# A change to a kernel

A Trainium2 kernel in raw Bass. Each change is traced through the code before it is run; then its result is given, and at the end why.

## The inputs

From the reference program:

~~~python
D_MODEL = 1024
BATCH = 1
SEQ = 1024
DEPTH = 2
DEC_BATCH = 8
DEC_SEQ = 8
PAST_LEN = 1024
PAGE_SIZE = 128
N_A = (DEPTH + 1) // 2
N_C = DEPTH // 2
HD = 64
H_A = (D_MODEL // 2) // HD
KVH = 2
HPG = H_A // KVH
L_CMP = 32
L_SEL = 64
N_SEL = 8
WINDOW = 512
ROPE_THETA = 10000.0
Q_BLOCK = 128
FORCE_BONUS = 1.0e4
NEG_INF = -1.0e30
TINY = 1.0e-30
C_B = D_MODEL // 2
CONV_W = 31
D_C = D_MODEL
POOL_WINDOWS = (2, 4, 8, 16)
N_POOL_GROUPS = 4
G_C = D_C // N_POOL_GROUPS
POOL_HIST = max(POOL_WINDOWS) - 1
D_FF = int(math.ceil(8 * D_MODEL / 3 / 256)) * 256
ALPHA = (2 * DEPTH) ** 0.25
BETA = (8 * DEPTH) ** -0.25
Q_COLS = H_A * HD
KV_COLS = KVH * HD
GATE_COLS = 3 * H_A
IN_A = Q_COLS + 6 * KV_COLS + GATE_COLS + 2 * C_B
OUT_A = Q_COLS + C_B
kernel_name = 'nsa_conformer_pool_deepnorm_step'
~~~

The reference program's inputs, by name, type and shape:

~~~text
x_prompt: float32 [1, 1024, 1024]
x_sample: float32 [8, 8, 1024]
cache_kv: float32 [1, 80, 128, 4, 2, 64]
state_win: float32 [1, 8, 512, 2, 2, 64]
state_conv: float32 [1, 8, 30, 512]
state_pool: float32 [1, 8, 15, 1024]
page_table: int32 [8, 8]
w_in_a: float32 [1, 1024, 2328]
w_cmp_k: float32 [1, 32, 64, 64]
pe_cmp_k: float32 [1, 32, 64]
w_cmp_v: float32 [1, 32, 64, 64]
pe_cmp_v: float32 [1, 32, 64]
conv_w: float32 [1, 31, 512]
conv_b: float32 [1, 512]
conv_ln_g: float32 [1, 512]
conv_ln_b: float32 [1, 512]
w_out_a: float32 [1, 1024, 1024]
w_in_c: float32 [1, 1024, 1024]
w_grp_c: float32 [1, 4, 256, 256]
scale_c: float32 [1, 1024]
w_out_c: float32 [1, 1024, 1024]
ln1_g: float32 [2, 1024]
ln1_b: float32 [2, 1024]
ln2_g: float32 [2, 1024]
ln2_b: float32 [2, 1024]
w1: float32 [2, 1024, 2816]
w3: float32 [2, 1024, 2816]
w2: float32 [2, 2816, 1024]
~~~

## The kernel

This version passes the check below. Parts that the changes do not touch are left out, as marked.

~~~python
from contextlib import ExitStack
import concourse.bass as bass
from concourse import mybir
F32 = mybir.dt.float32
F32R = mybir.dt.float32r
I32 = mybir.dt.int32
ACT = mybir.ActivationFunctionType
ALU = mybir.AluOpType
AX = mybir.AxisListType
P = 128
D = 1024
KT = D // P
NP_TOK = 1024
SB, SS = 8, 8
T = NP_TOK + SB * SS
CH = 364
NCH = 3
TP = CH * NCH
LAST = NP_TOK - 2 * CH
HD, G, R = 64, 2, 4
QT_N = NP_TOK // P
CW = 31
CT = 4
UEP = CW - 1 + NP_TOK
UES = CW - 1 + SS
UEW = UEP + SB * UES
FT = 22
# ... lines 28 to 33 stand in the diff
EPS = 1e-5
SCALE = HD ** -0.5
ALPHA = 4 ** 0.25
# ... lines 37 to 42 left out
IN_ORDER = ["ks", "kw", "gb0", "ga0", "kc", "vc", "vs", "gb1", "ga1", "vw", "gb2", "ga2",
            "q0", "q1", "gb3", "ga3", "q2", "q3", "gl"]
KV_AT = {"kc": 0, "vc": 1, "ks": 2, "vs": 3, "kw": 4, "vw": 5}
N_IN = len(IN_ORDER)
N_FFN = 3 * FT
AT_IN, AT_OUT = 0, N_IN
AT_F0 = AT_OUT + KT
AT_INC = AT_F0 + N_FFN
# ... lines 51 to 54 left out
RING = 3
EARLY = 24
assert N_W % RING == 0 and EARLY % RING == 0
PR_CW, PR_CB, PR_CG, PR_CN = 0, CT * CW, CT * CW + 4, CT * CW + 8
PR_SC = PR_CN + 4
PR_LN = PR_SC + 8
PR_N = PR_LN + 64
# ... lines 62 to 71 left out
SC_N = SC_SIN + NB * (1 + SB) + 3
def build(nc, xT, wst, params, consts, att_c, smp_c, cosT, sinT, pe_t, cw_k, cw_v, hist_c, hist_p, invc,
# ... lines 74 to 76 left out
    def place(name, shape, dt, at):
        return nc.alloc_sbuf_tensor_at(name, shape, dt, offset=at)
    def size(*dims):
        n = 4
        for d in dims:
            n *= d
        return -(-n // 32) * 32
    def region(n):
        at = base[0]
        base[0] += n
        return at
    r_x = region(2 * size(KT, TP))
# ... lines 89 to 93 left out
    XH = place("XH", [P, KT, TP], F32R, r_x)
    XL = place("XL", [P, KT, TP], F32R, r_x + size(KT, TP))
    XHf, XLf = XH[:, :, :].bitcast(F32), XL[:, :, :].bitcast(F32)
    Y = place("Y", [P, KT, TP], F32, r_y)
# ... lines 98 to 101 left out
    CST = place("CST", [P, 3, P], F32, r_c)
    PR = place("PR", [P, PR_N], F32, r_c + size(3 * P))
    ident, ones_d, ones_c = CST[:, 0, :], CST[:, 1, :], CST[:, 2, :]
    QT = place("QT", [P, R, TP], F32, r_y)
    KV4 = place("KV4", [P, 4, TP], F32, r_y + size(R, TP))
    KV2 = place("KV2", [P, 2, TP], F32, r_f)
    CA = place("CA", [P, CT, TP], F32, r_f + size(2, TP))
    r_u = r_f + size(2, TP) + size(CT, TP)
    UE = place("UE", [P, CT, UEW], F32, r_u)
    r_t = r_u + size(CT, UEW)
    COS = place("COS", [P, TP], F32, r_t)
    SIN = place("SIN", [P, TP], F32, r_t + size(TP))
    ROT = place("ROT", [P, TP], F32, r_t + 2 * size(TP))
    SG = place("SG", [P, TP], F32, r_t + 3 * size(TP))
    GT = place("GT", [24, TP], F32, r_t + 3 * size(TP))
    PTAB = place("PTAB", [1, 64], I32, r_t + 4 * size(TP))
# ... lines 118 to 129 stand in the diff
    KVP = [place(f"KVP{i}", [P, 16, 2, P], F32, r_x + i * g_bytes) for i in range(2)]
    KWS = [place(f"KWS{i}", [P, 2, W_HIST], F32, r_x + i * g_bytes + size(16, 256)) for i in range(2)]
# ... lines 132 to 134 left out
    SMC = place("SMC", [P, SC_N], F32, r_x + 2 * g_bytes + size(24, P))
# ... lines 136 to 144 left out
    VBD = scratch("VBD", [P, G, R * HD])
# ... lines 146 to 152 left out
    ST = scratch("ST", [P, 288])
    assert a[0] <= r_t + 3 * size(TP), (a[0], r_t)
    KR = place("KR", [P, 2, NB * (1 + SB)], F32, a[0] - size(288) - size(256) - size(512) - size(1024))
    f = [r_f]
    def ffn_t(name, shape, dt=F32):
        t = place(name, shape, dt, f[0])
        f[0] += size(*shape[1:])
        return t
    HH = ffn_t("HH", [P, 2, TP], F32R)
    HL = ffn_t("HL", [P, 2, TP], F32R)
    HHf = HH[:, :, :].bitcast(F32)
# ... lines 164 to 170 stand in the diff
    SUM = place("SUM", [P, 2, PUW], F32, s_at)
    POUT = place("POUT", [P, KT, 9, PH], F32, s_at + size(2, PUW))
    INV = place("INV", [P, 4, 16], F32, s_at + size(2, PUW) + size(KT, 9, PH))
    assert s_at + size(2, PUW) + size(KT, 9, PH) + 256 <= end
    SQC = place("SQC", [P, CT, CH], F32, pb_at)
    RSC = place("RSC", [P, CH], F32, pb_at + size(CT, CH))
    gsc = nc.dram_tensor("gate_bounce", (SB * SS, 24), F32, kind="Internal").ap()
    with ctx:
        PS = ctx.enter_context(nc.psum_tensor("PS", [P, 8, 512], F32))
        def sem(name):
            return ctx.enter_context(nc.semaphore(name))
        raw_loaded = [sem(f"raw_loaded{i}") for i in range(RING)]
        hi_done, pool_turn = sem("hi_done"), sem("pool_turn")
        w_split = sem("w_split")
        w_free = sem("w_free")
        c_loaded = sem("c_loaded")
# ... lines 187 to 189 left out
        full = {s: sem(f"full_{s}") for s in ("in", "out", "f0", "inc", "grp", "outc", "f1")}
        free = {s: sem(f"free_{s}") for s in ("in", "out", "inc", "grp", "outc")}
        set_free = {s: [sem(f"set_free_{s}_{q}") for q in range(2)] for s in ("f0", "f1")}
# ... lines 193 to 197 left out
        roped = sem("roped")
        gated = sem("gated")
# ... lines 200 to 206 stand in the diff
        job_done = sem("job_done")
        cmp_acc = sem("cmp_acc")
        att_c_loaded = sem("att_c_loaded")
        smp_c_loaded = sem("smp_c_loaded")
# ... lines 211 to 214 left out
        g_out, g_in = sem("g_out"), sem("g_in")
# ... lines 216 to 222 left out
        ms_hi = sem("ms_hi")
        ln_in, ln_mean, ln_cent, ln_sq = sem("ln_in"), sem("ln_mean"), sem("ln_cent"), sem("ln_sq")
# ... lines 225 to 230 stand in the diff
        p_pv, p_mixed = sem("p_pv"), sem("p_mixed")
        p_ot, p_ohi, p_olo = sem("p_ot"), sem("p_ohi"), sem("p_olo")
# ... lines 233 to 237 left out
        y_free = [sem("y_free0"), sem("y_free1")]
# ... lines 239 to 264 left out
        def turns():
# ... lines 266 to 273 left out
            for h in range(2):
                yield [(KR[:, 1, NB * (1 + 4 * h + j):NB * (2 + 4 * h + j)], P, NB) for j in range(4)], \
                    VCS[:, 4 * h:4 * h + 4, :], NB
# ... lines 277 to 282 stand in the diff
            sp.dma_start(PR[:, :], params).then_inc(c_loaded, 16)
            for k in range(KT):
                sp.dma_start(XRAW[:, k, :], xT[k]).then_inc(x_loaded, 16)
            sp.dma_start(COS[:, :], cosT).then_inc(c_loaded, 16)
# ... lines 287 to 291 left out
            def weights(start, n):
                with sp.Fori(0, n // RING) as it:
                    for s in range(RING):
                        sp.wait_ge(w_split, it * RING + start + s + 1)
                        sp.dma_start(RAW[:, s, :], wst[bass.ds(it * RING + start + s, 1), :, :]
                                     .rearrange("a p n -> (a p) n")).then_inc(raw_loaded[s], 16)
            weights(0, EARLY)
# ... lines 299 to 354 stand in the diff
                sp.dma_start(Y[:, k, :], xT[k]).then_inc(x_again, 16)
# ... lines 356 to 369 left out
        def _(pe):
            pe.sem_inc(w_free, RING)
            used = [0]
            def passes(out, w, x, start, stop):
                mm = pe.matmul(out, w[0], x[0], start=start, stop=False)
                if used[0]:
                    mm.then_inc(w_free, used[0])
                    used[0] = 0
                pe.matmul(out, w[1], x[0], start=False, stop=False)
                return pe.matmul(out, w[0], x[1], start=False, stop=stop)
            def weight(s, col):
                return WH[:, s, col:col + P], WL[:, s, col:col + P]
            def tile(n, s, bank_set, st, col=0, ks=range(KT), release=True, chunk_wait=None):
                pe.wait_ge(w_split, n + (1 + RING))
                for c in range(NCH):
                    if chunk_wait:
                        chunk_wait(c)
                    for q, k in enumerate(ks):
                        mm = passes(PS[:, 3 * bank_set + c, 0:CH], weight(s, col + q * P),
                                    (XH[:, k, c * CH:(c + 1) * CH], XL[:, k, c * CH:(c + 1) * CH]),
                                    q == 0, q == len(ks) - 1)
# ... lines 391 to 424 stand in the diff
            def compress(out, w, src):
                for p in range(NB):
# ... lines 427 to 443 stand in the diff
            pe.wait_ge(roped, 6)
            for n, (srcs, _, rows) in enumerate(TURNS):
# ... lines 446 to 462 left out
            for gi in range(4):
# ... lines 464 to 519 left out
                for bb, g, rows, feat, q, at in pairs():
# ... lines 521 to 524 left out
                    mm = pe.matmul(PS[rows, 7, 2 * HD:3 * HD], PTB[0:SS, 0, 4 * P + j:4 * P + j + 32],
                                   VN[:, 0, 2 * gi + bb, feat], start=False, stop=True)
                mm.then_inc(s_pv, 1)
# ... lines 528 to 534 stand in the diff
                feat = slice(g * HD, g * HD + HD)
# ... lines 536 to 603 left out
            pe.wait_ge(p_olo, QT_N)
            pe.wait_ge(p_mixed, 2 * QT_N)
            project("out", AT_OUT, KT)
            def ffn(st, layer, n0):
# ... lines 608 to 620 stand in the diff
                                            (HH[:, q, c * CH:(c + 1) * CH], HL[:, q, c * CH:(c + 1) * CH]),
# ... lines 622 to 628 stand in the diff
                    for q in range(2):
                        hidden(at + (n0 + q), (n0 + 4 + q) % RING, q, it * 2)
# ... lines 631 to 643 stand in the diff
                for m in range(2):
                    pe.wait_ge(free["grp"], 2 * g + m + 1)
                    tile(n, n % RING, m, "grp", col=(g % 2) * 512 + m * 256, ks=range(2 * g, 2 * g + 2),
# ... lines 647 to 656 stand in the diff
                act.sem_inc(s, 2)
            for s in set_free.values():
                act.sem_inc(s[0], 1)
            def banks(s):
# ... lines 661 to 667 stand in the diff
            rots = sgs = 0
            act.wait_ge(hist_loaded, 16 * CT)
            for n, name in enumerate(IN_ORDER):
# ... lines 671 to 696 left out
                elif name == "gl":
                    act.wait_ge(sg_free, CT)
                    act.activation(chunks(GT[0:24, :]), src[0:24], ACT.Sigmoid).then_inc(gl_done, 1)
                    act.wait_ge(gl_done, 1)
                else:
# ... lines 702 to 711 stand in the diff
            act.activation(GN[:, :, :].rearrange("p i n -> p (i n)"), PS[:, 4 + T_GATE % 2, 0:QT_N * 24], ACT.Copy).then_inc(turned_out, 1)
            act.wait_ge(turned, T_VBD + 1)
            act.wait_ge(vbd_zero, 1)
            for g in range(G):
                for r in range(R):
                    ins = act.activation(VBD[32 * r:32 * r + 32, g, r * HD:(r + 1) * HD],
# ... lines 718 to 722 left out
            for gi in range(4):
# ... lines 724 to 732 left out
                for kind in range(2):
# ... lines 734 to 744 left out
                    else:
                        act.wait_ge(s_pv, 3 * gi + 2)
# ... lines 747 to 771 stand in the diff
                i, g, kind, r, k0, nk = units[n]
                if kind == "cmp":
                    act.wait_ge(p_cin, 2 * i + g + 1)
                    act.activation(ST[:, 0:P], ST[:, 0:P], ACT.Exp, scale=SCALE).then_inc(p_cexp, 1)
# ... lines 776 to 778 left out
                at = 208 + 4 * (kind == "sel") + r
# ... lines 780 to 796 left out
            def ffn(st):
                def pair(it, first_pair):
                    for q in range(2):
# ... lines 800 to 808 left out
                        act.activation(HH[:, q, :], HT[:, q, :], ACT.Copy).then_inc(hh_done[q], 1)
                pair(0, True)
                with act.Fori(1, FG) as it:
# ... lines 812 to 821 stand in the diff
            act.dma_start(INV[:, :, :], invc).then_inc(inv_loaded, 16)
# ... lines 823 to 831 left out
                act.sem_inc(free["inc"], 1)
# ... lines 833 to 836 left out
            for m in range(KT):
                act.wait_ge(d_done, 2 * (m + 1))
                act.wait_ge(full["inc"], KT)
                act.activation(XH[:, m, 0:NP_TOK], UP[:, m, PH:PUP], ACT.Copy).then_inc(dh_done, 1)
                act.activation(XH[:, m, NP_TOK:T].rearrange("p (b s) -> p b s", b=SB),
                               UP[:, m, PUP:].rearrange("p (b u) -> p b u", b=SB)[:, :, PH:], ACT.Copy).then_inc(dh_done, 1)
# ... lines 843 to 856 stand in the diff
            def link(ins):
                chain[0] += 1
                ins.then_inc(dv, 1)
                dve.wait_ge(dv, chain[0])
# ... lines 861 to 922 left out
            rope(QT[:, 3, :])
# ... lines 924 to 930 stand in the diff
            link(dve.tensor_copy(QS[:, :, :, :].rearrange("p b r s -> p r b s"),
# ... lines 932 to 940 stand in the diff
                o = q ^ 1
# ... lines 942 to 948 left out
            for gi in range(4):
# ... lines 950 to 992 left out
                for g in range(G):
                    for bb in range(2):
                        at = (2 * gi + bb) * SS
# ... lines 996 to 1029 stand in the diff
            link(dve.memset(XL[:, 0:4, T:TP].bitcast(F32), 0.0))
            def mask(n):
                i, g, kind, r, k0, nk = units[n]
# ... lines 1033 to 1124 left out
            pairs_done = [0]
            def ffn(st):
                def hidden(it, q):
                    dve.wait_ge(full[st], it * 4 + (2 * q + 2))
                    dve.wait_ge(silu_done[q], it + (1 + pairs_done[0]))
                    dve.tensor_tensor(chunks(HT[:, q, :]), chunks(SL[:, :]), banks(1), ALU.mult).then_inc(ht_done[q], 1)
                    dve.wait_ge(ht_done[q], it + (1 + pairs_done[0]))
                    dve.sem_inc(set_free[st][1], 1)
# ... lines 1133 to 1142 stand in the diff
                            if first_time:
                                ins = dve.scalar_tensor_tensor(out=y, in0=y, scalar=ALPHA, in1=acc, op0=ALU.mult, op1=ALU.add)
# ... lines 1145 to 1153 stand in the diff
                def step(it, first_time):
                    hidden(it, 0)
# ... lines 1156 to 1160 left out
                with dve.Fori(2, FG) as it:
                    dve.wait_ge(y_free[0], it * 12 + (1 - 12 + 12 * pairs_done[0]))
                    dve.wait_ge(y_free[1], it * 12 + (1 - 12 + 12 * pairs_done[0]))
# ... lines 1164 to 1180 stand in the diff
            dve.wait_ge(inv_loaded, 16)
            for m in range(KT):
# ... lines 1183 to 1195 left out
            for m in range(KT):
                dve.wait_ge(dh_done, 2 * m + 2)
                link(dve.tensor_tensor(XL[:, m, 0:NP_TOK], UP[:, m, PH:PUP], XHf[:, m, 0:NP_TOK], ALU.subtract))
                dve.tensor_tensor(XL[:, m, NP_TOK:T].rearrange("p (b s) -> p b s", b=SB),
                                  UP[:, m, PUP:].rearrange("p (b u) -> p b u", b=SB)[:, :, PH:],
                                  XHf[:, m, NP_TOK:T].rearrange("p (b s) -> p b s", b=SB), ALU.subtract).then_inc(dl_done, 1)
            for m in range(KT):
                dve.wait_ge(zh_done, m + 1)
                dve.scalar_tensor_tensor(out=chunks(XL[:, m, :]), in0=banks(m % 2), scalar=PR[:, PR_SC + m:PR_SC + m + 1],
# ... lines 1205 to 1214 stand in the diff
    c = {}
    eye = np.eye(P, dtype=f)
# ... lines 1217 to 1285 left out
    rows = np.concatenate([cols[f"q{r}"] for r in range(R)] + [np.arange(512, 1024)])
# ... lines 1287 to 1319 left out
    kvT, conv, pool = o["kvT"], o["convT"], o["poolT"]
# ... lines 1321 to 1342 left out
~~~

## The check

Each version is built for the chip and then run in the instruction-level simulator with its race detector on. The run must end, and the outputs must be finite and agree with the reference within bounds. A version can fail by a data race, a semaphore race, a deadlock, NaN or inf, wrong values, a read of memory that it has not written, or a refusal by the build. The simulator fills memory that was never written with NaN and refuses most reads of bytes that still belong to an earlier tile. The race detector takes semaphore waits and drains, with what follows from them, as order. Queue order serves between TensorE's matmuls and transposes, except in the row-tile case below; on another engine it does not order a compute instruction's write after an earlier compute instruction's read, whatever the distance. It also counts as data races, when nothing orders them, two engines on one PSUM bank and 32-partition quadrant, reads included; two matmuls from different row tiles of one tiling mode into one bank and quadrant; and two Pool instructions in which different Q7 cores both read or both write the same 16 partitions, the cores being counted from each operand's start partition. A wait on an engine's compute instruction covers its earlier compute instructions. Most reads of SBUF or PSUM bytes last written under another tensor's name are refused, padding included.

## Change 1, to the kernel above

~~~diff
--- before.py
+++ after.py
@@ -28,6 +28,8 @@
 FG = FT // 2
 NB = 32
 PAGES = 8
+JOB = 32
+BATCH = 8
 NPOOL = 80
 BIG = 1.0e30
 TINY = 1.0e-30
@@ -118,12 +120,11 @@
     GN = place("GN", [P, QT_N, 24], F32, r_t + 4 * size(TP) + 256)
     GNS = place("GNS", [P, 4, 3], F32, r_t + 4 * size(TP) + 256 + size(QT_N * 24))
     MS = place("MS", [P, R, SB * SS], F32, r_t + 4 * size(TP) + 256 + size(QT_N * 24) + 64)
-    PEC = place("PEC", [P, 2, NB], F32, r_t + 4 * size(TP) + 256 + size(QT_N * 24) + 64 + 1024)
     assert 256 + r_t + 4 * size(TP) + 256 + size(QT_N * 24) + 64 + 1024 <= end
     def kv(name):
         i = KV_AT[name]
         return KV4[:, i, :] if i < 4 else KV2[:, i - 4, :]
-    PG = place("PG", [P, 2, 32, P], F32, r_x)
+    PG = place("PG", [P, 2, JOB, P], F32, r_x)
     CWK = place("CWK", [P, 32, P], F32, r_x + size(64, P))
     CWV = place("CWV", [P, 32, P], F32, r_x + size(96, P))
     g_bytes = size(16, 256) + size(2, 512) + size(2, 512)
@@ -164,7 +165,7 @@
     SL = ffn_t("SL", [P, TP])
     HT = ffn_t("HT", [P, 2, TP])
     SQ = ffn_t("SQ", [P, KT, CH])
-    RS = ffn_t("RS", [P, CH])
+    RS = ffn_t("RS", [P, 2, CH])
     assert f[0] <= end
     UP = place("UP", [P, KT, PUW], F32, r_f)
     s_at = r_f + size(KT, PUW)
@@ -200,7 +201,7 @@
         conv_step = sem("conv_step")
         dv = sem("dv")
         gl_done = sem("gl_done")
-        kv_stored = sem("kv_stored")
+        kv_stored, kc_stored = sem("kv_stored"), sem("kc_stored")
         cw_loaded = [sem("cw_loaded_k"), sem("cw_loaded_v")]
         pg_loaded = [sem("pg_loaded0"), sem("pg_loaded1")]
         pe_loaded, vbd_in = sem("pe_loaded"), sem("vbd_in")
@@ -225,6 +226,7 @@
         ln_var, ln_ve, ln_sqrt, ln_norm, ln_hi, ln_x = (sem("ln_var"), sem("ln_ve"), sem("ln_sqrt"), sem("ln_norm"),
                                                  sem("ln_hi"), sem("ln_x"))
         cv_act = sem("cv_act")
+        wn_scaled, wn_hi, wn_lo, wn_y = sem("wn_scaled"), sem("wn_hi"), sem("wn_lo"), sem("wn_y")
         p_scores, p_masked, p_exp = sem("p_scores"), sem("p_masked"), sem("p_exp")
         p_cin, p_cexp = sem("p_cin"), sem("p_cexp")
         p_t0, p_t1, p_c0, p_c1 = sem("p_t0"), sem("p_t1"), sem("p_c0"), sem("p_c1")
@@ -277,6 +279,16 @@
         TURNS = list(turns())
         T_GATE, T_VBD = len(TURNS), len(TURNS) + 1
         N_TURNS = len(TURNS) + 2
+        def page_loads(eng, job, part):
+            if job >= 2:
+                eng.wait_ge(job_done, job - 1)
+            n, b = JOB // 2, job % 2
+            for i0 in range(0, n, BATCH):
+                at = JOB * b + n * part + i0
+                pages = [eng.value_load(PTAB[0:1, at + i:at + i + 1], min_val=0, max_val=NPOOL - 1) for i in range(BATCH)]
+                for i, page in enumerate(pages):
+                    eng.dma_start(PG[:, b, n * part + i0 + i, :], cache[bass.ds(page, 1), :, job // 2, :]
+                                  .rearrange("a p n -> (a p) n")).then_inc(pg_loaded[b], 16)
         @block.sync
         def _(sp):
             sp.dma_start(CST[:, :, :], consts).then_inc(c_loaded, 16)
@@ -299,56 +311,54 @@
             sp.wait_ge(c_loaded, 5 * 16)
             sp.wait_ge(full["in"], N_IN)
             sp.dma_start(CWK[:, :, :], cw_k).then_inc(cw_loaded[0], 16)
+            sp.dma_start(CWV[:, :, :], cw_v).then_inc(cw_loaded[1], 16)
             for job in range(4):
-                if job >= 2:
-                    sp.wait_ge(job_done, job - 1)
-                kind, half = job // 2, job % 2
-                with sp.Fori(0, 32) as i:
-                    page = sp.value_load(PTAB[0:1, bass.ds(i + 32 * half, 1)], min_val=0, max_val=NPOOL - 1)
-                    sp.dma_start(PG[:, half, bass.ds(i, 1), :].rearrange("p a n -> p (a n)"),
-                                 cache[bass.ds(page, 1), :, kind, :].rearrange("a p n -> (a p) n")
-                                 ).then_inc(pg_loaded[half], 16)
+                page_loads(sp, job, 0)
                 if job == 0:
-                    sp.dma_start(CWV[:, :, :], cw_v).then_inc(cw_loaded[1], 16)
                     sp.wait_ge(gl_done, 1)
                     sp.wait_ge(roped, 6)
-                    for n in range(4):
-                        sp.dma_start(kvT[n], KV4[:, n, :]).then_inc(kv_stored, 16)
                     for n in range(2):
+                        sp.dma_start(kvT[n], KV4[:, n, :]).then_inc(kc_stored, 16)
+                        sp.dma_start(kvT[2 + n], KV4[:, 2 + n, :]).then_inc(kv_stored, 16)
                         sp.dma_start(kvT[4 + n], KV2[:, n, :]).then_inc(kv_stored, 16)
                     sp.dma_start(gsc.rearrange("t n -> n t"), GT[0:24, NP_TOK:T], allow_slow_non_contiguous=True).then_inc(g_out, 16)
-                if job == 1:
-                    sp.wait_ge(gated, CT)
-                    sp.dma_start(convT[:, :, 0, :], UE[:, :, NP_TOK:UEP]).then_inc(kv_stored, 16)
-                    for c in range(CT):
-                        sp.dma_start(convT[:, c, 1:, :], UE[:, c, UEP:].rearrange("p (b u) -> p b u", b=SB)
-                                     [:, :, SS:]).then_inc(kv_stored, 16)
-                    sp.wait_ge(g_out, 16)
-                    rows = gsc.rearrange("(gi bb s) (g r br) -> g r bb s gi br", g=G, r=R, bb=2, s=SS)
-                    for bb in range(2):
-                        for g in range(G):
-                            for r in range(R):
-                                at = 32 * (2 * bb + g) + r * SS
-                                sp.dma_start(GNS[at:at + SS, :, :], rows[g, r, bb]).then_inc(g_in, 16)
+            sp.wait_ge(gated, CT)
+            sp.dma_start(convT[:, :, 0, :], UE[:, :, NP_TOK:UEP]).then_inc(kv_stored, 16)
+            for c in range(CT):
+                sp.dma_start(convT[:, c, 1:, :], UE[:, c, UEP:].rearrange("p (b u) -> p b u", b=SB)
+                             [:, :, SS:]).then_inc(kv_stored, 16)
+            sp.wait_ge(g_out, 16)
+            rows = gsc.rearrange("(gi bb s) (g r br) -> g r bb s gi br", g=G, r=R, bb=2, s=SS)
+            for bb in range(2):
+                for g in range(G):
+                    for r in range(R):
+                        at = 32 * (2 * bb + g) + r * SS
+                        sp.dma_start(GNS[at:at + SS, :, :], rows[g, r, bb]).then_inc(g_in, 16)
             sp.wait_ge(conv_step, 2 * CW * CT)
             sp.wait_ge(roped, 6)
-            sp.wait_ge(kv_stored, 11 * 16)
+            sp.wait_ge(kv_stored, 9 * 16)
             sp.dma_start(ATC[:, :], att_c).then_inc(att_c_loaded, 16)
-            sp.wait_ge(job_done, 4)
-            sp.dma_start(SMC[:, :], smp_c).then_inc(smp_c_loaded, 16)
-            def sample_loads(gi):
+            def sample_pages(gi):
                 b2 = gi % 2
                 with sp.Fori(0, 16) as i:
                     page = sp.value_load(PTAB[0:1, bass.ds(i + 16 * gi, 1)], min_val=0, max_val=NPOOL - 1)
                     sp.dma_start(KVP[b2][:, bass.ds(i, 1), :, :].rearrange("p a k n -> p (a k n)"),
                                  cache[bass.ds(page, 1), :, 2:4, :].rearrange("a p k n -> (a p) (k n)")
                                  ).then_inc(sp_loaded[b2], 16)
+            def sample_windows(gi):
+                b2 = gi % 2
                 sp.dma_start(KWS[b2][:, :, :], swk[2 * gi:2 * gi + 2].rearrange("b p n -> p b n")).then_inc(sp_loaded[b2], 16)
                 sp.dma_start(VWS[b2][:, :, :, :], swv[2 * gi:2 * gi + 2].rearrange("b p k n -> p b k n")).then_inc(sp_loaded[b2], 16)
-            for gi in range(4):
+            sp.wait_ge(job_done, 3)
+            sample_pages(0)
+            sp.wait_ge(job_done, 4)
+            sp.dma_start(SMC[:, :], smp_c).then_inc(smp_c_loaded, 16)
+            sample_windows(0)
+            for gi in range(1, 4):
                 if gi >= 2:
                     sp.wait_ge(s_pv, 3 * (gi - 1))
-                sample_loads(gi)
+                sample_pages(gi)
+                sample_windows(gi)
             sp.dma_start(win_old, win_past).then_inc(stored, 16)
             sp.wait_ge(p_pv, len(units))
             for k in range(KT):
@@ -391,34 +401,67 @@
                 mm.then_inc(full[st], 1)
                 if release:
                     used[0] += 1
-            def project(st, n0, count, chunk_wait=None):
-                loops = (count - 1) // 6
-                done = 0
-                def one(n, s, q, first_wait):
+            def two_tiles(st, n0, L):
+                pe.wait_ge(w_split, n0 + 2 + RING)
+                for c in range(NCH):
+                    pe.wait_ge(wn_lo, KT * (NCH * (L - 1) + c + 1))
+                    for q in range(2):
+                        for k in range(KT):
+                            mm = passes(PS[:, 3 * q + c, 0:CH], weight((n0 + q) % RING, k * P),
+                                        (XH[:, k, c * CH:(c + 1) * CH], XL[:, k, c * CH:(c + 1) * CH]), k == 0, k == KT - 1)
+                        if c == NCH - 1:
+                            mm.then_inc(full[st], 1)
+                used[0] += 2
+            def project(st, n0, count, after_norm=None):
+                def one(n, s, q):
                     pe.wait_ge(free[st], n + 1)
-                    tile(n0 + n, s, q % 2, st, chunk_wait=first_wait)
-                one(0, n0 % RING, 0, chunk_wait)
-                done = 1
-                if loops:
+                    tile(n0 + n, s, q % 2, st)
+                if after_norm:
+                    pe.wait_ge(free[st], 2)
+                    two_tiles(st, n0, after_norm)
+                    done = 2
+                else:
+                    one(0, n0 % RING, 0)
+                    done = 1
+                loops = (count - done) // 6
+                if loops > 1:
+                    first_of = done
                     with pe.Fori(0, loops) as it:
                         for j in range(6):
-                            one(it * 6 + (1 + j), (n0 + 1 + j) % RING, 1 + j, None)
+                            one(it * 6 + (first_of + j), (n0 + first_of + j) % RING, first_of + j)
                     done += 6 * loops
                 for n in range(done, count):
-                    one(n, (n0 + n) % RING, n, None)
-            def layer_norm(L, src, ones, nk, base_n, last_cent):
+                    one(n, (n0 + n) % RING, n)
+            def mean(src, ones, nk, b, c):
+                pe.wait_ge(ln_in, b + c + 1)
+                for k in range(nk):
+                    mm = pe.matmul(PS[:, c, 0:CH], ones, src[:, k, c * CH:(c + 1) * CH], start=(k == 0), stop=(k == nk - 1))
+                    if k == 0 and used[0]:
+                        mm.then_inc(w_free, used[0])
+                        used[0] = 0
+                mm.then_inc(ln_mean, 1)
+            def var(sq, ones, nk, b, c):
+                pe.wait_ge(ln_sq, b + c + 1)
+                for k in range(nk):
+                    mm = pe.matmul(PS[:, 3 + c, 0:CH], ones, sq[:, k, :], start=(k == 0), stop=(k == nk - 1))
+                mm.then_inc(ln_var, 1)
+            def conv_norm():
                 for c in range(NCH):
-                    pe.wait_ge(ln_in, base_n + c + 1)
-                    for k in range(nk):
-                        mm = pe.matmul(PS[:, c, 0:CH], ones, src[:, k, c * CH:(c + 1) * CH],
-                                       start=(k == 0), stop=(k == nk - 1))
-                    mm.then_inc(ln_mean, 1)
-                sq = SQC if nk == CT else SQ
+                    mean(CA, ones_c, CT, 0, c)
                 for c in range(NCH):
-                    pe.wait_ge(ln_sq, base_n + c + 1)
-                    for k in range(nk):
-                        mm = pe.matmul(PS[:, 3 + c, 0:CH], ones, sq[:, k, :], start=(k == 0), stop=(k == nk - 1))
-                    mm.then_inc(ln_var, 1)
+                    var(SQC, ones_c, CT, 0, c)
+            def wide_mean(L, c):
+                mean(Y, ones_d, KT, NCH * L, c)
+            def wide_var(L, c):
+                var(SQ, ones_d, KT, NCH * L, c)
+            def norm_start(L):
+                wide_mean(L, 0)
+                wide_mean(L, 1)
+                wide_var(L, 0)
+            def norm_rest(L):
+                wide_mean(L, 2)
+                wide_var(L, 1)
+                wide_var(L, 2)
             pe.wait_ge(c_loaded, 5 * 16)
             pe.wait_ge(x_split, KT)
             project("in", AT_IN, N_IN)
@@ -427,17 +470,18 @@
                     mm = pe.matmul(out, w[:, p, :], src(p), start=(p == 0), stop=(p == NB - 1))
                 return mm
             pe.wait_ge(free["in"], 2 + N_IN)
-            for kind in range(2):
+            for job in range(4):
+                kind, half = job // 2, job % 2
                 w = (CWK, CWV)[kind]
                 pe.wait_ge(cw_loaded[kind], 16)
-                pe.wait_ge(pe_loaded, 16)
-                compress(PS[:, kind, 288:289], w, lambda p: PEC[:, kind, p:p + 1])
-                compress(PS[:, kind, 0:NB], w, lambda p: KV4[:, kind, 0:NP_TOK].rearrange("q (n p) -> q n p", p=NB)[:, :, p])
-                for half in range(2):
-                    pe.wait_ge(pg_loaded[half], 32 * 16 * (kind + 1))
-                    mm = compress(PS[:, kind, NB + half * P:NB + (half + 1) * P], w,
-                                  lambda p: PG[:, half, :, :].rearrange("q a (n p) -> q (a n) p", p=NB)[:, :, p])
-                    mm.then_inc(job_done, 1)
+                pe.wait_ge(pg_loaded[half], JOB * 16 * (kind + 1))
+                mm = compress(PS[:, kind, NB + half * P:NB + (half + 1) * P], w,
+                              lambda p: PG[:, half, :, :].rearrange("q a (n p) -> q (a n) p", p=NB)[:, :, p])
+                if half:
+                    pe.wait_ge(pe_loaded, 16 * 2)
+                    mm = compress(PS[:, kind, 288:288 + NB + 1], w,
+                                  lambda p: KV4[:, kind, 0:NP_TOK + NB].rearrange("q (n p) -> q n p", p=NB)[:, :, p])
+                mm.then_inc(job_done, 1)
             def turn_bank(n):
                 return 4 + n % 2
             pe.wait_ge(kr_done, 1)
@@ -528,7 +572,7 @@
                 pe.wait_ge(s_mixed, gi + 1)
                 pe.transpose(PS[0:HD, 5, 128:256], OC[:, 0, 0, :], ident).then_inc(s_outT, 1)
             pe.wait_ge(s_ms, 4)
-            layer_norm(0, CA, ones_c, CT, 0, None)
+            conv_norm()
             def scores(n):
                 i, g, kind, r, k0, nk = units[n]
                 b = 2 * (n % 2)
@@ -608,13 +652,18 @@
                 def hidden(n, s, bank_set, use):
                     pe.wait_ge(set_free[st][bank_set], use + 1)
                     tile(n, s, bank_set, st)
-                def second(n, s, it):
+                def second(n, s, it, last=False):
                     pe.wait_ge(w_split, n + (2 + RING))
                     for q in range(2):
                         pe.wait_ge(hl_done[q], it + layer * FG)
-                    for m in range(KT):
-                        for c in range(NCH):
-                            e = m * NCH + c
+                    order = [(m, c) for c in range(NCH) for m in range(KT)] if last else \
+                        [(m, c) for m in range(KT) for c in range(NCH)]
+                    for e, (m, c) in enumerate(order):
+                            if last and e == KT + 2:
+                                wide_mean(2 * layer + 2, 0)
+                            if last and e == 2 * KT + 2:
+                                wide_mean(2 * layer + 2, 1)
+                                wide_var(2 * layer + 2, 0)
                             pe.wait_ge(y_free[e % 2], it * 12 + (e // 2 - 12 + 1 + 12 * FG * layer))
                             for q in range(2):
                                 mm = passes(PS[:, 6 + e % 2, 0:CH], weight((s + q) % RING, m * P),
@@ -622,7 +671,10 @@
                                             q == 0, q == 1)
                             mm.then_inc(y_full[e % 2], 1)
                     used[0] += 2
-                for q in range(4):
+                for q in range(2):
+                    pe.wait_ge(set_free[st][q], 1)
+                two_tiles(st, n0, 2 * layer + 1)
+                for q in range(2, 4):
                     hidden(n0 + q, (n0 + q) % RING, q % 2, q // 2)
                 with pe.Fori(1, FG) as it:
                     at = 6 * it - 2
@@ -631,13 +683,12 @@
                     second(at + (n0 + 2), (n0 + 6) % RING, it)
                     for q in range(2):
                         hidden(at + (n0 + 4 + q), (n0 + 8 + q) % RING, q, it * 2 + 1)
-                second(n0 + N_FFN - 2, (n0 + N_FFN - 2) % RING, FG)
-            layer_norm(1, Y, ones_d, KT, 3, None)
-            pe.wait_ge(ln_x, 6)
+                second(n0 + N_FFN - 2, (n0 + N_FFN - 2) % RING, FG, last=True)
+                norm_rest(2 * layer + 2)
+            norm_start(1)
+            norm_rest(1)
             ffn("f0", 0, AT_F0)
-            layer_norm(2, Y, ones_d, KT, 6, None)
-            pe.wait_ge(ln_x, 9)
-            project("inc", AT_INC, KT)
+            project("inc", AT_INC, KT, after_norm=2)
             for g in range(4):
                 n = AT_GRP + g // 2
                 pe.wait_ge(dl_done, 8)
@@ -647,10 +698,9 @@
                          release=(g % 2 == 1 and m == 1))
             pe.wait_ge(zl_done, 8)
             project("outc", AT_OUTC, KT)
-            layer_norm(3, Y, ones_d, KT, 9, None)
-            pe.wait_ge(ln_x, 12)
+            norm_start(3)
+            norm_rest(3)
             ffn("f1", 1, AT_F1)
-            layer_norm(4, Y, ones_d, KT, 12, None)
         @block.scalar
         def _(act):
             for s in free.values():
@@ -661,7 +711,6 @@
                 return PS[:, 3 * s:3 * s + 3, 0:CH]
             def chunks(ap):
                 return ap.rearrange("p (c t) -> p c t", c=NCH)
-            act.dma_start(PEC[:, :, :], pe_t).then_inc(pe_loaded, 16)
             for k in range(KT):
                 act.wait_ge(x_loaded, 16 * KT)
                 act.activation(XH[:, k, :], XRAW[:, k, :], ACT.Copy).then_inc(x_hi, 1)
@@ -702,10 +751,18 @@
                     act.activation(chunks(kv(name)), src, ACT.Copy).then_inc(kv_evac, 1)
                     act.wait_ge(kv_evac, {"kc": 1, "vc": 2, "vs": 3, "vw": 4}[name])
                 act.sem_inc(free["in"], 1)
+            act.wait_ge(full["in"], N_IN)
+            act.wait_ge(c_loaded, 5 * 16)
+            for job in range(4):
+                page_loads(act, job, 1)
+                if job == 1:
+                    act.wait_ge(kc_stored, 16 * 2)
+                    for kind in range(2):
+                        act.dma_start(KV4[:, kind, NP_TOK:NP_TOK + NB], pe_t[:, kind]).then_inc(pe_loaded, 16)
             for n, (srcs, dst, rows) in enumerate(TURNS):
                 act.wait_ge(turned, n + 1)
                 if n == 0:
-                    act.wait_ge(kv_stored, 11 * 16)
+                    act.wait_ge(kv_stored, 9 * 16)
                     act.wait_ge(job_done, 4)
                 act.activation(dst, PS[0:rows, 4 + n % 2, 0:4 * P].rearrange("p (j t) -> p j t", j=4), ACT.Copy).then_inc(turned_out, 1)
             act.wait_ge(turned, T_GATE + 1)
@@ -747,25 +804,61 @@
                         move([(PTB[:, 0, 0:4 * P], PS[:, 6, 0:4 * P])])
                         move([(PTB[:, 1, 0:4 * P], PS[:, 6, 0:4 * P])])
                         move([(PTB[0:SS, 0, 4 * P:5 * P], PS[0:SS, 6, 0:P])])
-            def layer_norm(L, src, nk, base_n, split=True):
-                sq, rs = (SQC, RSC) if nk == CT else (SQ, RS)
+            def conv_norm():
                 for c in range(NCH):
-                    act.wait_ge(ln_cent, base_n + c + 1)
-                    if base_n + c and c:
-                        act.wait_ge(ln_var, base_n + c)
-                    act.activation(sq[:, 0:nk, :], src[:, :, c * CH:(c + 1) * CH], ACT.Square).then_inc(ln_sq, 1)
+                    act.wait_ge(ln_cent, c + 1)
+                    if c:
+                        act.wait_ge(ln_var, c)
+                    act.activation(SQC[:, :, :], CA[:, :, c * CH:(c + 1) * CH], ACT.Square).then_inc(ln_sq, 1)
                 for c in range(NCH):
-                    act.wait_ge(ln_ve, base_n + c + 1)
-                    act.activation(rs[:, :], rs[:, :], ACT.Sqrt).then_inc(ln_sqrt, 1)
-                    if nk == CT:
-                        act.wait_ge(ln_norm, base_n + c + 1)
-                        act.activation(src[:, :, c * CH:(c + 1) * CH], src[:, :, c * CH:(c + 1) * CH], ACT.Silu).then_inc(cv_act, 1)
-                        act.wait_ge(cv_act, c + 1)
-                        act.activation(XH[:, 4:8, c * CH:(c + 1) * CH], src[:, :, c * CH:(c + 1) * CH], ACT.Copy).then_inc(ln_hi, 1)
-                    elif split:
-                        act.wait_ge(ln_norm, base_n + c + 1)
-                        act.activation(XH[:, :, c * CH:(c + 1) * CH], src[:, :, c * CH:(c + 1) * CH], ACT.Copy).then_inc(ln_hi, 1)
-            layer_norm(0, CA, CT, 0)
+                    x = CA[:, :, c * CH:(c + 1) * CH]
+                    act.wait_ge(ln_ve, c + 1)
+                    act.activation(RSC[:, :], RSC[:, :], ACT.Sqrt).then_inc(ln_sqrt, 1)
+                    act.wait_ge(ln_norm, c + 1)
+                    act.activation(x, x, ACT.Silu).then_inc(cv_act, 1)
+                    act.wait_ge(cv_act, c + 1)
+                    act.activation(XH[:, 4:8, c * CH:(c + 1) * CH], x, ACT.Copy).then_inc(ln_hi, 1)
+            def wide_norm(L, g_at, last=False):
+                b = NCH * L
+                bias = PR_LN + g_at + KT
+                def square(c):
+                    act.wait_ge(ln_cent, b + c + 1)
+                    act.wait_ge(ln_var, b + c)
+                    act.activation(SQ[:, :, :], Y[:, :, c * CH:(c + 1) * CH], ACT.Square).then_inc(ln_sq, 1)
+                def root(c):
+                    act.wait_ge(ln_ve, b + c + 1)
+                    act.activation(RS[:, c % 2, :], RS[:, c % 2, :], ACT.Sqrt).then_inc(ln_sqrt, 1)
+                def high(c):
+                    for k in range(KT):
+                        act.wait_ge(wn_scaled, KT * (b - NCH + c) + k + 1)
+                        act.activation(XH[:, k, c * CH:(c + 1) * CH], Y[:, k, c * CH:(c + 1) * CH], ACT.Identity,
+                                       bias=PR[:, bias + k:bias + k + 1]).then_inc(wn_hi, 1)
+                def whole(c):
+                    for k in range(KT):
+                        act.wait_ge(wn_scaled if last else wn_lo, KT * ((b - NCH) + c) + k + 1)
+                        y = Y[:, k, c * CH:(c + 1) * CH]
+                        act.activation(y, y, ACT.Identity, bias=PR[:, bias + k:bias + k + 1]).then_inc(wn_y, 1)
+                square(0)
+                square(1)
+                root(0)
+                if last:
+                    square(2)
+                    whole(0)
+                    root(1)
+                    whole(1)
+                    root(2)
+                    whole(2)
+                    return
+                high(0)
+                square(2)
+                root(1)
+                whole(0)
+                high(1)
+                root(2)
+                whole(1)
+                high(2)
+                whole(2)
+            conv_norm()
             act.wait_ge(s_ms, 4)
             act.activation(XH[:, 0:4, NP_TOK:T], MS[:, :, :], ACT.Copy).then_inc(ms_hi, 1)
             def exps(n):
@@ -812,10 +905,10 @@
                     pair(it, False)
                 ht_base[0] += FG
             ht_base = [0]
-            layer_norm(1, Y, KT, 3)
+            wide_norm(1, 0)
             ffn("f0")
-            layer_norm(2, Y, KT, 6)
-            act.wait_ge(ln_x, 9)
+            wide_norm(2, 16)
+            act.wait_ge(wn_lo, KT * NCH * 2)
             for m in range(KT):
                 act.dma_start(UP[:, m, PUP:].rearrange("p (b u) -> p b u", b=SB)[:, :, 0:PH],
                               hist_p[:, m]).then_inc(hp_loaded, 16)
@@ -843,14 +936,14 @@
             for m in range(KT):
                 act.wait_ge(full["grp"], 2 * (m // 2) + 2)
                 act.activation(chunks(XH[:, m, :]), banks(m % 2), ACT.Identity, scale=PR[:, PR_SC + m:PR_SC + m + 1]).then_inc(zh_done, 1)
-            layer_norm(3, Y, KT, 9)
+            wide_norm(3, 32)
             ffn("f1")
-            layer_norm(4, Y, KT, 12, split=False)
+            wide_norm(4, 48, last=True)
             for c in range(NCH):
-                act.wait_ge(ln_norm, 12 + c + 1)
+                act.wait_ge(wn_y, KT * (3 * NCH + c + 1))
                 act.dma_start(yT[:, :, c * CH:(c + 1) * CH], Y[:, :, c * CH:(c + 1) * CH]).then_inc(stored, 16)
             act.wait_ge(stored, 16 * (1 + 1 + NCH))
-            act.wait_ge(kv_stored, 11 * 16)
+            act.wait_ge(kv_stored, 9 * 16)
         @block.vector
         def _(dve):
             chain = [0]
@@ -924,7 +1017,7 @@
             conv(3, range(8, CW))
             dve.wait_ge(conv_step, 2 * CW * CT)
             dve.wait_ge(job_done, 4)
-            dve.wait_ge(kv_stored, 11 * 16)
+            dve.wait_ge(kv_stored, 9 * 16)
             dve.wait_ge(smp_c_loaded, 16)
             dve.wait_ge(att_c_loaded, 16)
             dve.memset(VBD[:, :, :], 0.0).then_inc(vbd_zero, 1)
@@ -932,9 +1025,11 @@
                                  QT[:, :, NP_TOK:T].rearrange("p r (b s) -> p r b s", b=SB)))
             nkc = NB * (1 + SB)
             for kind in range(2):
-                link(dve.tensor_copy(ST[:, 250 + kind:251 + kind], PS[:, kind, nkc:nkc + 1]))
+                link(dve.tensor_copy(ST[:, 250 + kind:251 + kind], PS[:, kind, nkc + NB:nkc + NB + 1]))
             for kind in range(2):
-                link(dve.tensor_scalar(KR[:, kind, :], PS[:, kind, 0:nkc], ST[:, 250 + kind:251 + kind], None, ALU.add))
+                bias = ST[:, 250 + kind:251 + kind]
+                link(dve.tensor_scalar(KR[:, kind, 0:NB], PS[:, kind, nkc:nkc + NB], bias, None, ALU.add))
+                link(dve.tensor_scalar(KR[:, kind, NB:nkc], PS[:, kind, NB:nkc], bias, None, ALU.add))
             dve.sem_inc(kr_done, 1)
             rotc = PB[:, 0, 0:nkc]
             for q in range(4):
@@ -996,34 +1091,68 @@
                         src = PS[0:HD, 5, 128 + 32 * (2 * bb + g):128 + 32 * (2 * bb + g) + 32]
                         link(dve.tensor_copy(MS[g * HD:(g + 1) * HD, :, at:at + SS], src.rearrange("p (r s) -> p r s", r=R)))
                 dve.sem_inc(s_ms, 1)
-            def layer_norm(L, src, nk, base_n, pg, pb, split=True):
-                sq, rs = (SQC, RSC) if nk == CT else (SQ, RS)
+            def centre(x, nk, b, c):
+                dve.wait_ge(ln_mean, b + c + 1)
+                mean = PS[:, c:c + 1, 0:CH].to_broadcast([P, nk, CH])
+                dve.tensor_tensor(x, x, mean, ALU.subtract).then_inc(ln_cent, 1)
+            def conv_norm():
                 for c in range(NCH):
-                    x = src[:, :, c * CH:(c + 1) * CH]
-                    dve.wait_ge(ln_mean, base_n + c + 1)
-                    mean = PS[:, c:c + 1, 0:CH].to_broadcast([P, nk, CH])
-                    dve.tensor_tensor(x, x, mean, ALU.subtract).then_inc(ln_cent, 1)
+                    centre(CA[:, :, c * CH:(c + 1) * CH], CT, 0, c)
                 for c in range(NCH):
-                    x = src[:, :, c * CH:(c + 1) * CH]
-                    dve.wait_ge(ln_var, base_n + c + 1)
-                    dve.tensor_scalar(rs[:, :], PS[:, 3 + c, 0:CH], EPS, None, ALU.add).then_inc(ln_ve, 1)
-                    dve.wait_ge(ln_sqrt, base_n + c + 1)
-                    link(dve.reciprocal(rs[:, :], rs[:, :]))
-                    dve.wait_ge(ln_cent, base_n + c + 1)
-                    link(dve.tensor_tensor(x, x, rs[:, None, :].to_broadcast([P, nk, CH]), ALU.mult))
-                    for k in range(nk):
-                        ins = dve.tensor_scalar(x[:, k, :], x[:, k, :], PR[:, pg + k:pg + k + 1], PR[:, pb + k:pb + k + 1], ALU.mult, ALU.add)
-                        ins.then_inc(dv, 1)
-                    chain[0] += nk
+                    x = CA[:, :, c * CH:(c + 1) * CH]
+                    dve.wait_ge(ln_var, c + 1)
+                    dve.tensor_scalar(RSC[:, :], PS[:, 3 + c, 0:CH], EPS, None, ALU.add).then_inc(ln_ve, 1)
+                    dve.wait_ge(ln_sqrt, c + 1)
+                    link(dve.reciprocal(RSC[:, :], RSC[:, :]))
+                    dve.wait_ge(ln_cent, c + 1)
+                    link(dve.tensor_tensor(x, x, RSC[:, None, :].to_broadcast([P, CT, CH]), ALU.mult))
+                    for k in range(CT):
+                        dve.tensor_scalar(x[:, k, :], x[:, k, :], PR[:, PR_CG + k:PR_CG + k + 1], PR[:, PR_CN + k:PR_CN + k + 1],
+                                          ALU.mult, ALU.add).then_inc(dv, 1)
+                    chain[0] += CT
                     dve.wait_ge(dv, chain[0])
                     dve.sem_inc(ln_norm, 1)
-                    if split:
-                        dve.wait_ge(ln_hi, base_n + c + 1)
-                        k0 = 4 if nk == CT else 0
-                        dve.tensor_tensor(XL[:, k0:, c * CH:(c + 1) * CH], x, XHf[:, k0:, c * CH:(c + 1) * CH], ALU.subtract).then_inc(ln_x, 1)
+                    dve.wait_ge(ln_hi, c + 1)
+                    dve.tensor_tensor(XL[:, 4:, c * CH:(c + 1) * CH], x, XHf[:, 4:, c * CH:(c + 1) * CH], ALU.subtract).then_inc(ln_x, 1)
+            def wide_centre(L, c):
+                centre(Y[:, :, c * CH:(c + 1) * CH], KT, NCH * L, c)
+            def wide_norm(L, g_at, started=False, last=False):
+                b = NCH * L
+                gain, bias = PR_LN + g_at, PR_LN + g_at + KT
+                def plus_eps(c):
+                    dve.wait_ge(ln_var, b + c + 1)
+                    dve.tensor_scalar(RS[:, c % 2, :], PS[:, 3 + c, 0:CH], EPS, None, ALU.add).then_inc(ln_ve, 1)
+                def scale(c):
+                    dve.wait_ge(ln_sqrt, b + c + 1)
+                    link(dve.reciprocal(RS[:, c % 2, :], RS[:, c % 2, :]))
+                    dve.wait_ge(ln_cent, b + c + 1)
+                    for k in range(KT):
+                        y = Y[:, k, c * CH:(c + 1) * CH]
+                        dve.scalar_tensor_tensor(out=y, in0=y, scalar=PR[:, gain + k:gain + k + 1], in1=RS[:, c % 2, :],
+                                                 op0=ALU.mult, op1=ALU.mult).then_inc(wn_scaled, 1)
+                def low(c):
+                    dve.wait_ge(wn_scaled, KT * (b - NCH + c + 1))
+                    for k in range(KT):
+                        at = slice(c * CH, (c + 1) * CH)
+                        dve.wait_ge(wn_hi, KT * (b - NCH + c) + k + 1)
+                        dve.scalar_tensor_tensor(out=XL[:, k, at], in0=Y[:, k, at], scalar=PR[:, bias + k:bias + k + 1],
+                                                 in1=XHf[:, k, at], op0=ALU.add, op1=ALU.subtract).then_inc(wn_lo, 1)
+                if not started:
+                    wide_centre(L, 0)
+                    wide_centre(L, 1)
+                plus_eps(0)
+                scale(0)
+                wide_centre(L, 2)
+                for c in range(NCH):
+                    if c + 1 < NCH:
+                        plus_eps(c + 1)
+                    if not last:
+                        low(c)
+                    if c + 1 < NCH:
+                        scale(c + 1)
             dve.wait_ge(s_exp, 8)
             dve.sem_inc(ln_in, NCH)
-            layer_norm(0, CA, CT, 0, PR_CG, PR_CN)
+            conv_norm()
             dve.wait_ge(ms_hi, 1)
             link(dve.tensor_tensor(XL[:, 0:4, NP_TOK:T], MS[:, :, :], XHf[:, 0:4, NP_TOK:T], ALU.subtract))
             link(dve.memset(XH[:, 0:4, T:TP].bitcast(F32), 0.0))
@@ -1133,10 +1262,14 @@
                 def low(it, q):
                     dve.wait_ge(hh_done[q], it + (1 + pairs_done[0]))
                     dve.tensor_tensor(HL[:, q, :], HT[:, q, :], HHf[:, q, :], ALU.subtract).then_inc(hl_done[q], 1)
-                def sums(it, first_time):
-                    for m in range(KT):
-                        for c in range(NCH):
-                            e = m * NCH + c
+                def sums(it, first_time, last=False):
+                    order = [(m, c) for c in range(NCH) for m in range(KT)] if last else \
+                        [(m, c) for m in range(KT) for c in range(NCH)]
+                    if first_time:
+                        dve.wait_ge(wn_y, KT * NCH * (2 * (pairs_done[0] // FG) + 1))
+                    for e, (m, c) in enumerate(order):
+                            if last and e in (KT + 2, 2 * KT + 2):
+                                wide_centre(L, c - 1)
                             y = Y[:, m, c * CH:(c + 1) * CH]
                             acc = PS[:, 6 + e % 2, 0:CH]
                             dve.wait_ge(y_full[e % 2], it * 12 + (e // 2 - 12 + 1 + 12 * pairs_done[0]))
@@ -1145,9 +1278,10 @@
                             else:
                                 ins = dve.tensor_tensor(y, y, acc, ALU.add)
                             ins.then_inc(y_free[e % 2], 1)
-                def last_sums():
-                    for q in range(2):
-                        dve.wait_ge(y_free[q], 1 + 12 * (FG + pairs_done[0]))
+                            if last and m == KT - 1:
+                                for q in range(2):
+                                    dve.wait_ge(y_free[q], 1 + 12 * (FG - 1 + pairs_done[0]) + (KT // 2) * (c + 1))
+                                dve.sem_inc(ln_in, 1)
                 for q in range(2):
                     hidden(0, q)
                     low(0, q)
@@ -1164,17 +1298,16 @@
                     step(it, False)
                 for q in range(2):
                     dve.wait_ge(y_free[q], 1 + 12 * (FG - 1 + pairs_done[0]))
-                sums(FG, False)
-                last_sums()
+                L = 2 * (pairs_done[0] // FG) + 2
+                sums(FG, False, last=True)
                 pairs_done[0] += FG
-                dve.sem_inc(ln_in, NCH)
             for q in range(2):
                 dve.sem_inc(y_free[q], 1)
             dve.wait_ge(x_again, 16 * KT)
             residual("out", 1)
-            layer_norm(1, Y, KT, 3, PR_LN, PR_LN + 8)
+            wide_norm(1, 0)
             ffn("f0")
-            layer_norm(2, Y, KT, 6, PR_LN + 16, PR_LN + 24)
+            wide_norm(2, 16, started=True)
             dve.memset(UP[:, :, 0:PH], 0.0).then_inc(up_zero, 1)
             dve.wait_ge(up_zero, 1)
             dve.wait_ge(hp_loaded, 16 * KT)
@@ -1205,10 +1338,11 @@
                                          in1=chunks(XHf[:, m, :]), op0=ALU.mult, op1=ALU.subtract).then_inc(zl_done, 1)
                 dve.wait_ge(zl_done, m + 1)
                 dve.sem_inc(free["grp"], 1)
+            dve.wait_ge(wn_y, KT * NCH * 2)
             residual("outc", 3)
-            layer_norm(3, Y, KT, 9, PR_LN + 32, PR_LN + 40)
+            wide_norm(3, 32)
             ffn("f1")
-            layer_norm(4, Y, KT, 12, PR_LN + 48, PR_LN + 56, split=False)
+            wide_norm(4, 48, started=True, last=True)
 def constants():
     import numpy as np
     f = np.float32
~~~

### Trace

**Step 1. Inventory, in diff order.**
- Constants: JOB=32 and BATCH=8 are added.
- Layout: PEC goes. PG uses JOB. RS grows to [P,2,CH].
- Semaphores: kc_stored, wn_scaled, wn_hi, wn_lo and wn_y are new.
- SP: `page_loads` is unrolled and shared with ACT. CWV loads early. kc/vc stores count on kc_stored, the rest on kv_stored (9). Conv stores and gate loads move after the four jobs. sample_pages(0) starts at job_done 3.
- PE: `two_tiles`, `project`, split means and variances. Compress runs per job, with a 33-column group at PS[:,kind,288:321]. The last `second` is chunk-major.
- ACT: page loads, pe_t into KV4 columns 1024:1056, `conv_norm`, `wide_norm`, final waits on wn_y.
- DVE: KR from the new columns, `wide_norm`, chunk-major last `sums`.

**Step 2. Space.** From r_f: HH 8736, HL 8736, SL 4384, HT 8736, SQ 11648, RS 2912, in all 45152 bytes. r_t is r_f + 8736 + 17472 + 21728 = r_f + 47936, and `end` lies above it. RS fits.

**Step 3. Page loads.** n=16. SP part 0 takes pages 0..15 and ACT part 1 takes 16..31, in batches 0 and 8. The PTAB index is 32*b+16*part+i0+i, at most 63. Together 32 DMAs give 512 on pg_loaded[b], and PE waits 512*(kind+1). Job 2 refills PG[0] after job_done 1, job 3 refills PG[1] after job_done 2. Job 2's increments follow PE's 512 wait through job_done, so no early increment can satisfy it. ACT waits `full["in"]` N_IN and c_loaded 80 before touching the XH bytes or PTAB. Eight loaded values are held per batch and 64 per engine over the four jobs. How the builder recycles them is not printed, and the Trainium skill does not say.

**Step 4. Can these waits lock?** SP: job 0 part, gl_done, roped 6, stores, then jobs 1 to 3. ACT: jobs 0 and 1, then kc_stored 32, pe_t, then job 2 on job_done 1. PE job 0 needs only both parts and CWK. PE job 1 needs pe_loaded 32, which ACT gives before its job 2 wait. The waits run forward only.

**Step 5. pe_t over KV4.** Does it clobber sample tokens before they are stored? `act.wait_ge(kc_stored, 16 * 2)` holds it until both full-row stores have landed. By the Trainium skill's DMA page the full increment means the data has landed, and both stores' 32 are required. The compress reads columns 0:1056 as 33 groups of 32, so column 32 of the output is the pe term. Its PSUM column is 288+32=320, which DVE reads as nkc+NB. KR[0:32] comes from 288:320 and KR[32:288] from the pages. All three groups in one bank close before the next starts, and the Trainium skill's PSUM page says a first matmul clears bits, not data. The values match.

**Step 6. Removed store waits.** kv_stored now receives 4+1+4=9 increments of 16, matching every wait. Overwriting code that no longer covers kc/vc also waits job_done 4, which follows pe_loaded and so kc_stored. ATC waits conv_step, roped and kv_stored, not job_done 4. Its address is left out.

**Step 7. Early sample pages.** KVP[0] covers r_x to r_x+16384, exactly PG[:,0]. Its last reader is job 2, job_done 3. KWS[0] starts at 16384, inside PG[:,1], and is loaded after job_done 4. Closed.

**Step 8. Norm pipeline, L=1, b=3.** DVE: centre 0, 1, eps 0, scale 0, centre 2, eps 1, low 0, scale 1, eps 2, low 1, scale 2, low 2. ACT: square 0, 1, root 0, high 0, square 2, root 1, whole 0, high 1, root 2, whole 1, high 2, whole 2. PE: mean 0, 1, var 0, mean 2, var 1, 2. low 0 needs high 0; square 2 needs centre 2 and var 1; root 1 needs eps 1, issued before low 0; root 2 needs eps 2, issued before low 1. Each is reachable. Counts: wn_scaled, wn_hi and wn_lo start at 8*(b-3), each adding 8 per chunk; norm 4 skips only hi and lo.

**Step 9. Write after read on Y and RS.** ACT's `whole` overwrites Y that ACT's `high` read, and queue order does not cover that. It waits wn_lo k+1, and DVE produced that after wn_hi k+1, so the read has finished. In the last norm, square's read precedes ln_sq, ln_var, and then wn_scaled. RS[0] is rewritten by eps 2 after scale 0 read it. With `low`, the wn_scaled wait orders it. In the last norm `low` is absent, but scale 1's linked reciprocal is a later DVE instruction that is waited on, which covers scale 0.

**Step 10. PSUM and two_tiles.** Chunk c writes banks c and 3+c after wn_lo 8*(3(L-1)+c+1). For c=0, centre 0 and eps 0 have released banks 0 and 3. For c=2, eps 2 has released bank 5. The w_split wait n0+5 equals tile n0+1's old threshold. Afterwards used=2 is flushed by the next tile, leaving used=1 at the Fori entry as before. "inc": done=2, tiles 2..7 unrolled, the first waiting free 3. "in": (19-1)//6=3 loops.

**Step 11. Last second/sums.** Elements are e=8c+m. PE issues mean 0 before e=10, and DVE gave ln_in after e=7 with y_free at 1+12(FG-1)+4. DVE centres chunk 0 before its e=10, then e=18 mirrors it with centre 1. PE's var 0 at e=18 needs ACT square 0, which needs centre 0 from e=10; ACT has left its ffn because hl_done FG was met. That same wait shows banks 0 to 5 drained. Middle example e=12: PE waits 12(FG-1)+7, DVE having released elements through e=10. It is reachable. `L` is set before the last `sums` call.

**Step 12. Y readers after the norms.** sums(first_time) waits wn_y 24, or 72 in layer 1. residual("outc") waits 48. Stores wait 8*(9+c+1), so 80, 88, 96. XH rewrites for the pool follow wn_lo 48 and full["inc"]. UP bytes over SQ are free: wn_lo 48 follows every ln_var of norm 2.

**Step 13. Operands.** `Identity` with a [P,1] bias, and scalar_tensor_tensor with SBUF inputs all starting at partition 0, are legal. XL = (y+bias)-XH gives the residue of the same sum.

**Step 14. Weighing.** No fault follows from the printed lines. The riskiest new access is ACT's in-place `whole` on Y, closed by the wn_lo wait. The remaining doubt is the 64 unrolled value loads per engine and the unseen addresses. The forecast is a pass.

Verdict before the run: it passes the check (chance of passing: 82 in 100).

### Result

The version passed the check.

## Why change 1 passed

A near version deadlocked:

~~~text
DeadlockException: Deadlock detected!
simulate(): machine quiescent with 12 timeline(s) still parked — deadlock:
  Core 0: PL waits for PE, PE waits for PL.
  The program has branches, so an instruction said to be still to come may never run.
  Core 0: PL is stuck at I-1385 (EventSemaphore, just before kernel.py:375): w_free (Sem106) is 94 and must be >= 95. PE I-6617 (Matmult, kernel.py:384) would add 2, but comes 1 instruction after I-6616, where PE is stuck; 25 more instructions would add to it.
[cut]
~~~

From that version to this one:

~~~diff
--- before.py
+++ after.py
@@ -437,4 +437,7 @@
                 for k in range(nk):
                     mm = pe.matmul(PS[:, c, 0:CH], ones, src[:, k, c * CH:(c + 1) * CH], start=(k == 0), stop=(k == nk - 1))
+                    if k == 0 and used[0]:
+                        mm.then_inc(w_free, used[0])
+                        used[0] = 0
                 mm.then_inc(ln_mean, 1)
             def var(sq, ones, nk, b, c):
~~~

The place that could most easily have broken is the weight release ahead of `project("inc", AT_INC, KT, after_norm=2)`. AT_INC is 19+8+66=93. The last `second` ends with `used[0] += 2`, so the releases of tiles 91 and 92 stay pending until a later matmul carries them.

`two_tiles` first runs `pe.wait_ge(w_split, n0 + 2 + RING)`, that is 98, and so needs tile 94 split before any of its own `passes` can release anything. In the near version `mean` carried no release. w_free stayed at 3+91=94, while PL was parked on "must be >= 95". The +2 sat on I-6617, one instruction after I-6616, where PE was stuck. That I-6616 is this w_split wait is likely, since the message does not name its semaphore, and PL's splitting code is left out.

Here `norm_rest(2 * layer + 2)` calls `wide_mean`, whose first matmul does `mm.then_inc(w_free, used[0])`. That brings w_free to 96 before the wait.

The kernel before the change had no release in its norm. There `tile` waited only for n0+4=97, tile 93, which by the same count needs w_free 94, and its first `passes` then released the two. The deciding rule, that a pending release must be issued before a wait that depends on it, comes from the code and the message.

The trace in hindsight. The pass was forecast without closing the deciding risk. Step 10 came nearest: it notes that n0+5 equals the old threshold of tile n0+1, but not that this wait now stands ahead of tile n0's `passes`, which used to carry the release. It follows `used` only "Afterwards" and never counts the 2 left by the last `second`. Step 4 tests the page-load waits alone, and step 8 lists the PE means without their new w_free increment.

Step 3's doubt about 64 unrolled value loads per engine is settled by the passing run for the build and simulator. Step 6 rests on a left-out address for ATC, and the run shows no fault there. A run on a chip is not run.

To carry over. When a change merges tiles and waits for several weight slots before the first matmul, count the releases still held in a Python-side counter at that point and find an earlier instruction that issues them.
